# A change to a kernel

A Trainium2 kernel in Tile for eight cores. Each change is traced through the code before it is run; then its result is given, and at the end why.

## The inputs

From the reference program:

~~~python
D_MODEL = 1024
BATCH = 1
SEQ = 512
DEPTH = 1
HEAD_DIM = 64
N_HEADS_NSA = 8
N_KV_NSA = 2
GROUP_NSA = N_HEADS_NSA // N_KV_NSA
N_HEADS_FOX = 8
MIX_WIDTH = (N_HEADS_NSA + N_HEADS_FOX) * HEAD_DIM
NSA_Q_W = N_HEADS_NSA * HEAD_DIM
NSA_KV_W = N_KV_NSA * HEAD_DIM
FOX_W = N_HEADS_FOX * HEAD_DIM
PROJ_SIZES = (NSA_Q_W, NSA_KV_W, NSA_KV_W, NSA_KV_W, NSA_KV_W, NSA_KV_W, NSA_KV_W,
              3 * N_HEADS_NSA, FOX_W, FOX_W, FOX_W, N_HEADS_FOX)
IN_WIDTH = sum(PROJ_SIZES)
D_FF = 2816
D_PLE = 256
ROPE_THETA = 500000.0
ROT_DIM = HEAD_DIM // 4
CMP_BLOCK = 32
CMP_STRIDE = 16
CMP_HIDDEN = 256
SEL_BLOCK = 64
SEL_TOPK = 16
WINDOW = 512
NSA_Q_BLOCK = 32
FOX_Q_BLOCK = 128
FORCED_SCORE = 1e6
EPS = 1e-6
NEG = -1e30
kernel_name = 'hybrid_nsa_fox_macaron_ple'
~~~

The reference program's inputs, by name, type and shape, before any split over the cores:

~~~text
x: bfloat16 [1, 512, 1024]
p: bfloat16 [1, 1, 512, 256]
ffn1_norm: bfloat16 [1, 1024]
ffn1_wg: bfloat16 [1, 1024, 2816]
ffn1_wu: bfloat16 [1, 1024, 2816]
ffn1_wd: bfloat16 [1, 2816, 1024]
mix_norm: bfloat16 [1, 1024]
w_in: bfloat16 [1, 1024, 2848]
b_forget: bfloat16 [1, 8]
q_norm_nsa: bfloat16 [1, 64]
k_norm_cmp: bfloat16 [1, 64]
k_norm_slc: bfloat16 [1, 64]
k_norm_win: bfloat16 [1, 64]
cmp_pos_k: bfloat16 [1, 32, 64]
cmp_pos_v: bfloat16 [1, 32, 64]
cmp_k_w1: bfloat16 [1, 2048, 256]
cmp_k_w2: bfloat16 [1, 256, 64]
cmp_v_w1: bfloat16 [1, 2048, 256]
cmp_v_w2: bfloat16 [1, 256, 64]
q_norm_fox: bfloat16 [1, 64]
k_norm_fox: bfloat16 [1, 64]
out_norm_nsa: bfloat16 [1, 512]
out_norm_fox: bfloat16 [1, 512]
w_out: bfloat16 [1, 1024, 1024]
ffn2_norm: bfloat16 [1, 1024]
ffn2_wg: bfloat16 [1, 1024, 2816]
ffn2_wu: bfloat16 [1, 1024, 2816]
ffn2_wd: bfloat16 [1, 2816, 1024]
ple_gate_norm: bfloat16 [1, 1024]
ple_w_gate: bfloat16 [1, 1024, 1024]
ple_w_proj: bfloat16 [1, 256, 1024]
ple_norm: bfloat16 [1, 1024]
~~~

## The kernel

This version passes the check below. Parts that the changes do not touch are left out, as marked.

~~~python
import numpy as np
import ml_dtypes
import concourse.bass as bass
from concourse import mybir
BF = mybir.dt.bfloat16
F16 = mybir.dt.float16
F32 = mybir.dt.float32
I32 = mybir.dt.int32
AF = mybir.ActivationFunctionType
ALU = mybir.AluOpType
AX = mybir.AxisListType
GROUPS = [list(range(8))]
# ... lines 13 to 190 left out
def _consts():
# ... lines 192 to 199 left out
    cb = np.concatenate([-eye, np.ones((128, 128)), causal, np.triu(np.ones((128, 128))), blk, 0.25 * eye, mcq], 1)
# ... lines 201 to 204 left out
    cos = np.ones((128, 512))
# ... lines 206 to 211 left out
        cos[o + 8:o + 16] = np.cos(ang)
        sin[o:o + 8] = np.sin(ang)
        sin[o + 8:o + 16] = -np.sin(ang)
    c16 = np.concatenate([eye, perm, eye[:, 64:128], perm[:, 64:128], cos, sin], 1).astype(np.float16)
    return cb, c16
def kernel(tc, ins, outs):
    nc = tc.nc
    EN = mybir.EngineType
    V, A, P, T, S = nc.vector, nc.scalar, nc.gpsimd, nc.tensor, nc.sync
    cb_np, c16_np = _consts()
    cb_d = nc.inline_tensor(cb_np, name="cbf")
    c16_d = nc.inline_tensor(c16_np, name="c16d")
    idb_d = nc.inline_tensor(np.eye(128).astype(ml_dtypes.bfloat16), name="idb")
    pid = S.partition_id()
    out = outs[0][0]
    with tc.sbuf_pool(name="wp", bufs=1) as wp, tc.sbuf_pool(name="sp", bufs=1) as sp, \
            tc.sbuf_pool(name="tp", bufs=2) as tp, tc.psum_pool(name="ps", bufs=1) as pp, \
            tc.manual_schedule(engines={EN.PE, EN.Activation, EN.DVE}):
        rot = [0]
        def psum(shape, dt=F32, bank=None):
            if bank is None:
                bank = rot[0]
                rot[0] = (rot[0] + 1) % 8
# ... lines 235 to 251 stand in the diff
        def load_ffn(nm, chunks, dma, between=None):
            wg = wp.tile([128, 8, 352], BF, name=nm + "g")
            wu = wp.tile([128, 8, 352], BF, name=nm + "u", tag="fu")
            wd = wp.tile([128, 3, 1024], BF, name=nm + "d", tag="fd")
            gv = ins[nm + "_wg"][0].rearrange("(t p) c -> p t c", p=128)
            uv = ins[nm + "_wu"][0].rearrange("(t p) c -> p t c", p=128)
            n = 8 // chunks
            for c in range(chunks):
                if between and c == chunks // 2:
                    between()
                dma(out=wg[:, c * n:(c + 1) * n, :], in_=gv[:, c * n:(c + 1) * n, :])
                dma(out=wu[:, c * n:(c + 1) * n, :], in_=uv[:, c * n:(c + 1) * n, :])
            dv = ins[nm + "_wd"][0]
            dma(out=wd[:, 0:2, :], in_=dv[0:256, :].rearrange("(t p) c -> p t c", p=128))
            dma(out=wd[0:96, 2, :], in_=dv[256:352, :])
            return wg, wu, wd
        f1 = load_ffn("ffn1", 4, S.dma_start, between=lambda: load_x((2, 3)))
        S.dma_start(out=cb[:], in_=cb_d[:, :])
        x64 = wp.tile([64, 1024], BF, name="x64")
        S.dma_start(out=x64[:], in_=ins["x"][0][bass.ds(pid * 64, 64), :])
        def gain_cols(nm, dma=S.dma_start):
            g = wp.tile([128, 8], BF, name="gc_" + nm)
            dma(out=g[:], in_=ins[nm][0, :].rearrange("(t p) -> p t", p=128))
            return g
        gmix = gain_cols("mix_norm")
        w = ins["w_in"][0]
        win = wp.tile([128, 8, 708], BF, name="win")
        def wpiece(col, src, n):
            S.dma_start(out=win[:, :, col:col + n], in_=src.rearrange("(t p) c -> p t c", p=128))
# ... lines 281 to 295 left out
        c16 = wp.tile([128, c16_np.shape[1]], F16, name="c16")
        S.dma_start(out=c16[:], in_=c16_d[:, :])
        id16, perm, shift, shiftp = c16[:, 0:128], c16[:, 128:256], c16[:, 256:320], c16[:, 320:384]
        cos2, sin2 = c16[:, 384:896], c16[:, 896:1408]
        gh = wp.tile([128, 3], BF, name="gh")
        for i, (a, b) in enumerate((("q_norm_nsa", "q_norm_fox"), ("k_norm_slc", "k_norm_fox"), ("k_norm_win", None))):
            for o, nm in ((0, a), (64, b)):
                if nm:
                    S.dma_start(out=gh[o:o + 64, i:i + 1], in_=ins[nm][0, :].rearrange("(p o) -> p o", o=1))
        gkc = wp.tile([32, 64], BF, name="gkc")
        S.dma_start(out=gkc[0:31, :], in_=ins["k_norm_cmp"][0, :].partition_broadcast(31))
        bfg = wp.tile([128, 1], BF, name="bfg")
        S.dma_start(out=bfg[:], in_=ins["b_forget"][0, bass.ds(pid, 1)].partition_broadcast(128))
        w1t = wp.tile([128, 2, 16, 256], BF, name="w1t", tag="w1")
        w1 = {"k": w1t[:, 0], "v": w1t[:, 1]}
        S.dma_start(out=w1["k"], in_=ins["cmp_k_w1"][0].rearrange("(j p) c -> p j c", p=128))
        NOSYNC = mybir.DependencyInfo(mybir.DependencyClass.NoSync, mybir.DependencyReason.DATA)
        tables = {"cur": None, "users": []}
        def preload(name):
            i = A.preload_act_table_set(name)
            for u in tables["users"]:
                tc.add_manual_dep(i.ins, u.ins.name, NOSYNC, reason="act table order")
            tables["cur"], tables["users"] = i, []
        def act(o, i_, func, **kw):
            i = A.activation(o, i_, func, **kw)
            if tables["cur"] is not None:
# ... lines 322 to 350 stand in the diff
            tg = f"rq{shape[0]}_{shape[1]}"
            y = tp.tile(shape, F32, name="rqy", tag=tg)
            act(y[:], v, AF.Ln, bias=eps_t[0:shape[0], :], scale=scale)
            act(y[:], y[:], AF.Exp, scale=-0.5)
            return y
        def scaled_and_ss(hps, gain, mat, odt=F32, between=None):
            ss = psum([128, 64])
            hg = tp.tile([128, 8, 64], odt, name="hg", tag="hg" if odt == F32 else "hgb")
            sq = tp.tile([128, 512], BF, name="sq")
            for c, (h, d0, n) in enumerate(hps):
                A.activation(sq[:, d0 * 64:(d0 + n) * 64], h, AF.Square)
                V.tensor_tensor(hg[:, d0:d0 + n, :], h.rearrange("p (d t) -> p d t", d=n), bc(gain[:, d0:d0 + n], 2, [128, n, 64]), op=ALU.mult)
                for d in range(d0, d0 + n):
                    mm(ss[:], mat, sq[:, d * 64:(d + 1) * 64], d == 0, d == 7)
                if between:
                    between(c, hg)
            return hg, ss
        def normed(hps, gain, odt, nm, mat=None, scale=1.0 / 1024, parts=(8,)):
            hg, ss = scaled_and_ss(hps, gain, ones if mat is None else mat)
            R = rsqrt(ss[:], scale, [128, 64])
            res = []
            d = 0
            for i, n in enumerate(parts):
                a = sp.tile([128, n, 64], odt, name=f"{nm}_{i}")
                V.tensor_tensor(a[:], hg[:, d:d + n, :], bc(R[:], 1, [128, n, 64]), op=ALU.mult)
                res.append(a)
# ... lines 377 to 393 stand in the diff
            def up(ft, d, h=None):
                m = FT[ft]
                for k, wt in ((0, wg), (1, wu)):
                    if (ft, k) not in gu:
                        gu[ft, k] = psum([128, 512])
# ... lines 399 to 441 stand in the diff
                for d in range(4, 8):
                    up(0, d)
# ... lines 444 to 491 stand in the diff
            lo = sp.tile([128, 512], BF, name=nm + "lo")
            for h, d0, n in hs:
                sl = slice(d0 * 64, (d0 + n) * 64)
                A.copy(hi[:, sl], h)
                V.tensor_tensor(lo[:, sl], h, hi[:, sl], op=ALU.subtract)
            return [hi, lo]
        preload("natural_log_exp_and_others")
        warm = wp.tile([128, 640], BF, name="warm")
        P.memset(warm[:, 0:512], 0.0)
        P.memset(warm[:, 512:640], 1.0)
        def heat(n):
            o = psum([128, 512])
            for _ in range(n):
                mm(o[:], warm[:, 0:128], warm[:, 0:512], True, True)
        gf1f = wp.tile([128, 8], F32, name="gf1f")
        P.tensor_copy(gf1f[:], gf1[:])
# ... lines 508 to 527 stand in the diff
            rl = tp.tile([128, 4], F32, name="rl")
            V.tensor_copy(rh[:], rx[:])
            V.tensor_tensor(rl[:], rx[:], rh[:], op=ALU.subtract)
            for k, r in enumerate((rh, rl)):
# ... lines 532 to 539 stand in the diff
        xo = sp.tile([128, 512], BF, name="xo")
        def own_x():
            pt = psum([128, 8, 64], BF)
# ... lines 543 to 553 stand in the diff
        P.memset(cosA[64:128, :], 1.0)
        P.tensor_copy(sinA[0:64, :], sin2[0:64, :])
        P.memset(sinA[64:128, :], 0.0)
        ghf = sp.tile([128, 3], F32, name="ghf")
        P.tensor_scalar(ghf[:, 0:1], gh[:, 0:1], 0.125, None, op0=ALU.mult)
        P.tensor_copy(ghf[:, 1:2], gh[:, 1:2])
        P.memset(ghf[64:128, 2:3], 1.0)
        P.tensor_copy(ghf[0:64, 2:3], gh[0:64, 2:3])
        ctab = wp.tile([128, 3, 512], F16, name="ctab")
        stab = wp.tile([128, 3, 512], F16, name="stab")
        for g in range(3):
            P.tensor_scalar(ctab[:, g, :], (cosA[:] if g < 2 else cos2), ghf[:, g:g + 1], None, op0=ALU.mult)
            P.tensor_scalar(stab[:, g, :], (sinA[:] if g < 2 else sin2), ghf[:, g:g + 1], None, op0=ALU.mult)
        bfc = sp.tile([128, 1], F32, name="bfc")
        P.tensor_copy(bfc[:], bfg[:])
        vv = sp.tile([128, 4, 3, 65], BF, name="vv")
        P.memset(vv[:, :, :, 64:65], 1.0)
        vcm = sp.tile([32, 65], BF, name="vcm")
        P.memset(vcm[:], 1.0)
        aF = sp.tile([128, 8, 512], F16, name="aF", tag="xT")
        cps_ = []
        for d in range(8):
            cps_.append(V.tensor_copy(aF[:, d, :].rearrange("p (r t) -> p r t", r=8), aT[d]))
        SYNC = mybir.DependencyInfo(mybir.DependencyClass.Sync, mybir.DependencyReason.DATA)
        def gated(**kw):
            i = S.dma_start(**kw)
            tc.add_manual_dep(i.ins, cps_[7].ins.name, SYNC, reason="load behind the exchange")
            return i
        w2, pos = {}, {}
        for s in ("k", "v"):
            pos[s] = wp.tile([128, 16], BF, name="pos" + s)
            gated(out=pos[s][:], in_=ins[f"cmp_pos_{s}"][0].rearrange("(j a) d -> (a d) j", a=2))
            if s == "v":
                gated(out=w1[s], in_=ins["cmp_v_w1"][0].rearrange("(j p) c -> p j c", p=128))
        for s in ("k", "v"):
            w2[s] = wp.tile([128, 2, 64], BF, name="w2" + s)
            gated(out=w2[s][:], in_=ins[f"cmp_{s}_w2"][0].rearrange("(j p) c -> p j c", p=128))
        gout = wp.tile([128, 8], BF, name="gout")
        gated(out=gout[0:64, :], in_=ins["out_norm_nsa"][0, :].rearrange("(r p) -> p r", p=64))
        gated(out=gout[64:128, :], in_=ins["out_norm_fox"][0, :].rearrange("(r p) -> p r", p=64))
        wo = wp.tile([128, 8, 1024], BF, name="wo", tag="wo")
        gated(out=wo[0:64], in_=ins["w_out"][0][0:512, :].rearrange("(r p) c -> p r c", p=64))
        gated(out=wo[64:128], in_=ins["w_out"][0][512:1024, :].rearrange("(r p) c -> p r c", p=64))
        gf2 = gain_cols("ffn2_norm", gated)
        f2 = load_ffn("ffn2", 1, gated)
        gpl = gain_cols("ple_gate_norm", gated)
        gpn = gain_cols("ple_norm", gated)
        wpp = wp.tile([128, 2, 1024], BF, name="wpp")
        gated(out=wpp[:], in_=ins["ple_w_proj"][0].rearrange("(t p) c -> p t c", p=128))
        p64 = wp.tile([64, 256], BF, name="p64")
        gated(out=p64[:], in_=ins["p"][0, 0])
        G = [psum([128, 512]) for _ in range(4)]
        gbank = [(rot[0] - 4 + g) % 8 for g in range(4)]
        def proj(g, d):
            mm(G[g][:].rearrange("p (a b) -> p a b", a=8), win[:, d, g * 128:(g + 1) * 128], aT[d], d == 0, d == 7)
# ... lines 609 to 611 left out
        qkT = sp.tile([128, 3, 512], F16, name="qkT")
        kcp = {k: sp.tile([128, 16, 32], BF, name="kcp" + k) for k in ("k", "v")}
        for s in ("k", "v"):
            P.tensor_copy(kcp[s][:, :, 31], pos[s][:])
        def gatherb(eng, s, lo, hi, src, first):
            for half in range(2):
                v = src[lo:hi, :].rearrange("p (n j two) -> p j n two", two=2, j=8)
                eng(kcp[s][lo:hi, 8 * half:8 * half + 8, 0:31], v[:, :, half:half + 31, first])
# ... lines 620 to 624 left out
        def pst(name, shape, dt=F32):
            ps_[name] = psum(shape, dt, bank=tasks[name]["bank"])
            return ps_[name]
        shared = {"R0": "snd1", "R1": "snd2", "R2": "rcv1", "zs0": "rcv2"}
        def sbt(name, shape, dt=F32):
            sb_[name] = sp.tile(shape, dt, name=name, **({"tag": shared[name]} if name in shared else {}))
            return sb_[name]
        MMC = 0.000513
        def cp(name):
            return A.copy if tasks[name]["eng"] == "ACT" else V.tensor_copy
        for g in range(4):
# ... lines 636 to 641 left out
            def f_zs(g=g):
                A.copy(sbt(f"zs{g}", [128, 512], F16)[:], G[g][:])
            task(f"zs{g}", "ACT", 0.48, [f"G{g}"], f_zs, frees=[f"G{g}"])
            for nm, dt, tab in (("sq", BF, None), ("t1", F16, ctab), ("t2", F16, stab)):
                def f_m(g=g, nm=nm, dt=dt, tab=tab):
                    z = sb_[f"zs{g}"]
                    V.tensor_tensor(sbt(f"{nm}{g}", [128, 512], dt)[:], z[:], z[:] if tab is None else tab[:, g, :], op=ALU.mult)
                task(f"{nm}{g}", "DVE", 0.335, [f"zs{g}"], f_m)
            def f_ss(g=g):
                mm(pst(f"ss{g}", [128, 512])[:], blk, sb_[f"sq{g}"][:], True, True)
            task(f"ss{g}", "PE", 0.27, [f"sq{g}"], f_ss, alloc="M")
            def f_ro(g=g):
                o = pst(f"ro{g}", [128, 512])
                mm(o[:], id16, sb_[f"t1{g}"][:], True, False)
                mm(o[:], perm, sb_[f"t2{g}"][:], False, True)
            task(f"ro{g}", "PE", 0.53, [f"t1{g}", f"t2{g}"], f_ro, alloc="M")
            def f_rl(g=g):
                act(sbt(f"R{g}", [128, 512])[:], ps_[f"ss{g}"][:], AF.Ln, bias=eps_t[:], scale=1.0 / 64)
            task(f"rl{g}", "ACT", 0.57, [f"ss{g}"], f_rl, frees=[f"ss{g}"])
            def f_re(g=g):
                act(sb_[f"R{g}"][:], sb_[f"R{g}"][:], AF.Exp, scale=-0.5)
            task(f"re{g}", "ACT", 0.52, [f"rl{g}"], f_re)
            def f_qk(g=g):
                m = 128 if g < 2 else 64
                V.tensor_tensor(qkT[0:m, g, :], ps_[f"ro{g}"][0:m, :], sb_[f"R{g}"][0:m, :], op=ALU.mult)
            task(f"qk{g}", "DVE", 0.6, [f"re{g}", f"ro{g}"], f_qk, frees=[f"ro{g}"])
        def f_lo():
            o = pst("lo", [64, 512])
            mm(o[:], shift, sb_["t12"][:], True, False)
            mm(o[:], shiftp, sb_["t22"][:], False, True)
        task("lo", "PE", 0.53, ["t12", "t22"], f_lo, alloc="M")
        task("kku", "ACT", 0.52, ["ro2"], lambda: gatherb(cp("kku"), "k", 64, 128, ps_["ro2"], 1), frees=["ro2"], alt=("DVE", 0.65))
        task("kkl", "DVE", 0.65, ["lo"], lambda: gatherb(cp("kkl"), "k", 0, 64, ps_["lo"], 0), frees=["lo"], alt=("ACT", 0.52))
        task("kvu", "ACT", 0.52, ["G3"], lambda: gatherb(cp("kvu"), "v", 64, 128, G[3], 1), frees=["G3"], alt=("DVE", 0.65))
        task("kvl", "DVE", 0.65, ["G3"], lambda: gatherb(cp("kvl"), "v", 0, 64, G[3], 0), frees=["G3"], alt=("ACT", 0.52))
        gafl = sp.tile([128, 4, 4], F32, name="gafl")
        for c in range(2):
            def f_vp(c=c):
                z = pst(f"vp{c}", [128, 2, 196])
                for i in range(2):
                    t = 2 * c + i
                    for d in range(8):
                        mm(z[:, i, :], aF[:, d, t * 128:(t + 1) * 128], win[:, d, 512:708], d == 0, d == 7)
# ... lines 685 to 688 left out
            def f_vv(c=c):
                A.copy(vv[:, 2 * c:2 * c + 2, :, 0:64], ps_[f"vp{c}"][:, :, 0:192].rearrange("p t (a b) -> p t a b", a=3))
            task(f"vv{c}", "ACT", 0.37, [f"vp{c}"], f_vv, frees=[f"vp{c}"])
        def split3(x, nm):
            c3 = sbt(nm, [128, 4, 3], BF)
            res = sp.tile([128, 4], F32, name=nm + "r")
# ... lines 695 to 720 left out
        def sigm(nm, src, shape, us, deps, frees=()):
            task(nm + "0", "DVE", us, deps, lambda: V.tensor_scalar(sbt(nm, shape)[:], src(), -40.0, None, op0=ALU.max), frees=frees)
            task(nm + "1", "ACT", us, [nm + "0"], lambda: act(sb_[nm][:], sb_[nm][:], AF.Exp, scale=-1.0))
            task(nm + "2", "ACT", us, [nm + "1"], lambda: act(sb_[nm][:], sb_[nm][:], AF.Ln, bias=1.0))
            task(nm + "3", "ACT", us, [nm + "2"], lambda: act(sb_[nm][:], sb_[nm][:], AF.Exp, scale=-1.0))
        sigm("sg", lambda: gafl[:, :, 0:3], [128, 4, 3], 0.1, ["gf0", "gf1"])
        nmx = sp.tile([128, 3, 4], F32, name="nmx")
        prs = sp.tile([128, 3, 1280], BF, name="prs", tag="xsb")
        pqs = [sp.tile([128, 1280], BF, name=f"pqs{k}", tag=tg) for k, tg in enumerate(("snd0", "rcv0", "hid"))]
        oab = sp.tile([128, 4, 2, 64], BF, name="oab")
        acc = sp.tile([128, 4, 64], F32, name="oacc")
# ... lines 732 to 738 left out
        def merge_tasks(u, dep):
            O = lambda: ps_["O" + u]
            if u == "f":
                task("m2f", "DVE", 0.09, [dep], lambda: V.reciprocal(sbt("rcf", [128, 4])[:], O()[:, :, 64]))
                task("m4f", "DVE", 0.335, ["m2f"], lambda: V.tensor_tensor(oab[:, :, 1, :], O()[:, :, 0:64], bc(sb_["rcf"][:], 2, [128, 4, 64]), op=ALU.mult), frees=["Of"])
# ... lines 744 to 747 left out
            task("m3" + u, "DVE", 0.07, ["m2" + u, "sg3"], lambda: V.tensor_tensor(sb_["rc" + u][:], sb_["sg"][:, :, k], sb_["rc" + u][:], op=ALU.mult))
            def f4():
                merged.append(u)
                r = bc(sb_["rc" + u][:], 2, [128, 4, 64])
                if len(merged) == 1:
                    V.tensor_tensor(acc[:], O()[:, :, 0:64], r, op=ALU.mult)
                else:
                    t2 = tp.tile([128, 4, 64], F32, name="t2m")
                    V.tensor_tensor(t2[:], O()[:, :, 0:64], r, op=ALU.mult)
                    if len(merged) == 2:
                        P.tensor_tensor(acc[:], acc[:], t2[:], op=ALU.add)
                    else:
                        V.tensor_tensor(oab[:, :, 0, :], acc[:], t2[:], op=ALU.add)
            task("m4" + u, "DVE", 0.5, ["m3" + u], f4, frees=["O" + u])
        for u in "swf":
            ui = units[u][2]
            for i in range(4):
# ... lines 765 to 768 left out
                def fA(u=u, i=i, n=n, key=key):
                    qT, kT, ui = units[u]
                    z = pst("A" + key, [128, 512])
                    mm(z[:, 0:n], qT[:, i * 128:(i + 1) * 128], kT[:, 0:n], True, False)
                    if u == "f":
                        mm(z[:, 0:n], ones[0:3, :], sb_["crow"][:, 0:n], False, False)
                    mm(z[:, n - 128:n], ident, cmask, False, True)
                task("A" + key, "PE", (n * (2 if u == "f" else 1) + 128) * MMC, ["qk0", "qk2" if u == "w" else "qk1"] + (["crow"] if u == "f" else []), fA, alloc="S")
                def fr(i=i, n=n, key=key, ui=ui):
                    V.tensor_reduce(nmx[:, ui, i:i + 1], ps_["A" + key][:, 0:n], axis=AX.X, op=ALU.max, negate=True)
                task("r" + key, "DVE", 0.067 + n * 0.00104, ["A" + key], fr)
                def fB(i=i, n=n, key=key, ui=ui, pr=pr):
                    act(pr, ps_["A" + key][:, 0:n], AF.Exp, bias=nmx[:, ui, i:i + 1])
                task("B" + key, "ACT", 0.145 + n * 0.000826, ["r" + key], fB, frees=["A" + key])
                def fC(i=i, key=key, pr=pr):
                    o = pst("C" + key, [128, 512], BF)
                    for j in range(i + 1):
                        T.transpose(o[:, j * 128:(j + 1) * 128], pr[:, j * 128:(j + 1) * 128], ident)
# ... lines 787 to 790 left out
                def fD(u=u, i=i, ui=ui, pq=pq):
                    if i == 0:
                        pst("O" + u, [128, 4, 65])
                    for j in range(i + 1):
                        mm(ps_["O" + u][:, i, :], pq[:, j * 128:(j + 1) * 128], vv[:, j, ui, :], j == 0, j == i)
# ... lines 796 to 798 left out
        for si, s in enumerate("kv"):
            def f_h(si=si, s=s):
                if si == 0:
                    pst("hk", [128, 4, 32])
                for m in range(2):
                    for j in range(16):
                        mm(ps_["hk"][:, si * 2 + m, :], w1[s][:, j, m * 128:(m + 1) * 128], kcp[s][:, j, :], j == 0, j == 15)
            task("h" + s, "PE", 0.8, [f"k{s}u", f"k{s}l"] + (["hk"] if si else []), f_h, alloc=None if si else "M", ready=(2.5, 6.0)[si])
        def f_hb():
            posb = sp.tile([128, 4, 1], F32, name="posb")
            V.tensor_copy(posb[:], ps_["hk"][:, :, 31:32])
            V.tensor_tensor(sbt("hb", [128, 4, 31])[:], ps_["hk"][:, :, 0:31], posb[:].broadcast_to([128, 4, 31]), op=ALU.add)
            gated(out=wp_late(), in_=ins["ple_w_gate"][0].rearrange("(t p) c -> p t c", p=128))
        wpg = []
        def wp_late():
            wpg.append(wp.tile([128, 8, 1024], BF, name="wpg", tag="w1"))
# ... lines 815 to 817 left out
        task("hs", "POOL", 0.4, ["ht3"], lambda: P.tensor_tensor(sbt("hs", [128, 4, 31], BF)[:], sb_["ht"][:], sb_["hb"][:], op=ALU.mult))
        def f_cv():
            o = pst("cv", [32, 2, 64])
            for si, s in enumerate("kv"):
                for m in range(2):
                    mm(o[0:31, si, :], sb_["hs"][:, si * 2 + m, :], w2[s][:, m, :], m == 0, m == 1)
        task("cv", "PE", 0.15, ["hs"], f_cv, alloc="M")
        task("vcm", "ACT", 0.1, ["cv"], lambda: A.copy(vcm[0:31, 0:64], ps_["cv"][0:31, 1, :]), frees=["cv"])
        def f_kj():
            A.activation(sbt("kj", [32, 64])[0:31, :], ps_["cv"][0:31, 0, :], AF.Square, accum_out=sbt("ks", [32, 1])[0:31, :])
        task("kj", "ACT", 0.2, ["cv"], f_kj)
        task("kr1", "ACT", 0.19, ["kj"], lambda: act(sbt("kr", [32, 1])[0:31, :], sb_["ks"][0:31, :], AF.Ln, bias=eps_t[0:31, :], scale=1.0 / 64))
        task("kr2", "ACT", 0.1, ["kr1"], lambda: act(sb_["kr"][0:31, :], sb_["kr"][0:31, :], AF.Exp, scale=-0.5))
        task("kcn", "DVE", 0.2, ["kr2"], lambda: V.scalar_tensor_tensor(sbt("kcn", [32, 64], F16)[0:31, :], ps_["cv"][0:31, 0, :], sb_["kr"][0:31, :], gkc[0:31, :], op0=ALU.mult, op1=ALU.mult), frees=["cv"])
        task("kt", "PE", 0.05, ["kcn"], lambda: T.transpose(pst("kt", [64, 32], F16)[:, 0:31], sb_["kcn"][0:31, :], id16[0:31, 0:31]), alloc="M")
        task("ktc", "DVE", 0.08, ["kt"], lambda: V.tensor_copy(sbt("kcmT", [64, 31], F16)[:], ps_["kt"][:, 0:31]), frees=["kt"])
        def f_sc():
            sc = pst("sc", [128, 4, 31])
            mm(sc[:].rearrange("p a b -> p (a b)"), ident, mcq, True, False)
            for i in range(4):
                mm(sc[:, i, :], qkT[0:64, 0, i * 128:(i + 1) * 128], sb_["kcmT"][:], False, i == 3)
# ... lines 839 to 842 left out
        task("pcn", "ACT", 0.2, ["xc"], lambda: act(sbt("pcn", [128, 4, 31], BF)[:], sb_["xc"][:], AF.Exp))
        def f_ptc():
            o = pst("ptc", [32, 512], BF)
            for i in range(4):
                T.transpose(o[0:31, i * 128:(i + 1) * 128], sb_["pcn"][:, i, :], ident)
        task("ptc", "PE", 0.22, ["pcn"], f_ptc, alloc="M")
        task("pcc", "DVE", 0.33, ["ptc"], lambda: cp("pcc")(sbt("pc", [32, 512], BF)[0:31, :], ps_["ptc"][0:31, :]), frees=["ptc"], alt=("ACT", 0.48))
        def f_oc():
            o = pst("Oc", [128, 4, 65])
            for i in range(4):
                mm(o[:, i, :], sb_["pc"][0:31, i * 128:(i + 1) * 128], vcm[0:31, :], True, True)
        task("Oc", "PE", 0.22, ["pcc", "vcm"], f_oc, alloc="O")
        merge_tasks("c", "Oc")
        for item in SCHEDULE.split():
            n, eng, bank = item.split(":")
            assert eng == tasks[n]["eng"] or eng == tasks[n]["alt"][0]
            tasks[n]["eng"] = eng
            tasks[n]["bank"] = (int(bank) + gbank[0]) % 8 if bank else None
        for item in SCHEDULE.split():
            tasks[item.split(":")[0]]["fn"]()
        pt = psum([128, 512], BF)
        for t in range(4):
# ... lines 865 to 889 stand in the diff
        pTt = sp.tile([128, 2, 64], BF, name="pTt")
        V.tensor_copy(pTt[:], ptp[:])
        ep = psum([128, 512])
        for d in range(8):
            for i in range(2):
                mm(ep[:, d * 64:(d + 1) * 64], wpp[:, i, d * 128:(d + 1) * 128], pTt[:, i, :], i == 0, i == 1)
# ... lines 896 to 907 stand in the diff
                    mm(zgs[c][:, d * 64:(d + 1) * 64], wpg[0][:, k, (c * nd + d) * 128:(c * nd + d + 1) * 128], a[:, k, :], k == 0, k == 7)
        a3, ss = scaled_and_ss(h3, gpl, ones, BF)
        R3 = rsqrt(ss[:], 1.0 / 1024, [128, 64])
        preload("exp_and_others")
        for c in range(NC_):
            gate(c, range(8), a3)
        outr = out.rearrange("(r p) f -> p r f", p=64)
        zr, tz, oss = [], [], []
        h3of = {d: (h, (d - d0) * 64) for h, d0, n in h3 for d in range(d0, d0 + n)}
        for c in range(NC_):
            zr.append(sp.tile([128, nd, 64], F32, name=f"zr{c}"))
            V.tensor_tensor(zr[c][:], zgs[c][:].rearrange("p (a b) -> p a b", a=nd), bc(R3[:], 1, [128, nd, 64]), op=ALU.mult)
            act(zr[c][:], zr[c][:], AF.Tanh, scale=0.5)
        for c in range(NC_):
            ge = tp.tile([128, nd * 64], F32, name="ge")
            V.scalar_tensor_tensor(ge[:], zr[c][:].rearrange("p a b -> p (a b)"), 1.0, e[:, c * nd:(c + 1) * nd, :].rearrange("p a b -> p (a b)"), op0=ALU.add, op1=ALU.mult)
# ... lines 924 to 930 stand in the diff
            A.copy(os_[:], pt[:].rearrange("p a b -> p (a b)"))
            oss.append(os_)
        w_ = nd * 128
        ogs = [sp.tile([64, 8, w_], BF, name=f"og{c}", tag=("snd0", "rcv0", "ag2", "xsb")[c]) for c in range(NC_)]
        with tc.collective(replica_groups=GROUPS, shared_outs=[g[:] for g in ogs], sems=NC_) as cc:
            incs = [cc.remote_dma_broadcast_einops(ogs[c][:], oss[c][:], remote_sem=cc.sems[c], repeat="R p f -> S p R f") for c in range(NC_)]
            for c in range(NC_):
                cc.wait_inc(cc.sems[c], incs[c], acquire=[ogs[c][:]])
        for c in range(NC_):
            S.dma_start(out=outr[:, :, c * w_:(c + 1) * w_], in_=ogs[c][:])
~~~

## The check

Each version is built for the chip and then run in the instruction-level simulator with its race detector on. The run must end, and the outputs must be finite and agree with the reference within bounds. A version can fail by a data race, a semaphore race, a deadlock, NaN or inf, wrong values, a read of memory that it has not written, or a refusal by the build. The simulator fills memory that was never written with NaN and refuses most reads of bytes that still belong to an earlier tile. Tile gives a tile its slot at its first write; tiles of one tag take their slots in the order in which the code first writes them, while other ready work may be reordered; a deadlock over slots is found when the kernel is built.

## Change 1, to the kernel above

~~~diff
--- before.py
+++ after.py
@@ -235,17 +235,18 @@
             return pp.tile(shape, dt, name="ps", tag=f"ps{bank}")
         def mm(o, l, r, start, stop):
             return T.matmul(o, l, r, start=start, stop=stop)
-        gf1 = wp.tile([128, 8], BF, name="gc_f1")
-        S.dma_start(out=gf1[:], in_=ins["ffn1_norm"][0, :].rearrange("(t p) -> p t", p=128))
-        ident = wp.tile([128, 128], BF, name="idbs")
-        S.dma_start(out=ident[:], in_=idb_d[:, :])
-        ident = ident[:]
         x_sb = sp.tile([128, 4, 1024], BF, name="x_sb", tag="xsb")
         xv = ins["x"][0].rearrange("(t p) c -> p t c", p=128)
         def load_x(ts):
             for t in ts:
                 S.dma_start(out=x_sb[:, t, :], in_=xv[:, t, :])
-        load_x((0, 1))
+        ident = wp.tile([128, 128], BF, name="idbs")
+        gf1 = wp.tile([128, 8], BF, name="gc_f1")
+        load_x((0,))
+        S.dma_start(out=ident[:], in_=idb_d[:, :])
+        load_x((1,))
+        S.dma_start(out=gf1[:], in_=ins["ffn1_norm"][0, :].rearrange("(t p) -> p t", p=128))
+        ident = ident[:]
         cb = wp.tile([128, cb_np.shape[1]], BF, name="cb")
         negid, ones, cmask, triu, blk, qident = [cb[:, i * 128:(i + 1) * 128] for i in range(6)]
         mcq = cb[:, 768:892]
@@ -322,29 +323,8 @@
                 tc.add_manual_dep(i.ins, tables["cur"].ins.name, NOSYNC, reason="act table order")
             tables["users"].append(i)
             return i
-        cnt = [0]
-        def newton(v, shape):
-            cnt[0] += 1
-            tg = f"nw{shape[0]}_{shape[1]}"
-            y = tp.tile(shape, F32, name="nwy", tag=tg + "y")
-            a = tp.tile(shape, F32, name="nwa", tag=tg + "a")
-            yi = y[:].bitcast(I32)
-            V.tensor_scalar(yi, v.bitcast(I32), 1, None, op0=ALU.logical_shift_right)
-            V.tensor_scalar(yi, yi, -1.0, MAGIC, op0=ALU.mult, op1=ALU.add)
-            for _ in range(3):
-                V.scalar_tensor_tensor(a[:], y[:], -0.5, y[:], op0=ALU.mult, op1=ALU.mult)
-                V.tensor_tensor(a[:], a[:], v, op=ALU.mult)
-                V.scalar_tensor_tensor(y[:], a[:], 1.5, y[:], op0=ALU.add, op1=ALU.mult)
-            return y
         def bc(ap, axis, shape):
             return ap.unsqueeze(axis).broadcast_to(shape)
-        def sigmoid(x, shape, nm):
-            y = sp.tile(shape, F32, name=nm)
-            V.tensor_scalar(y[:], x, -40.0, None, op0=ALU.max)
-            act(y[:], y[:], AF.Exp, scale=-1.0)
-            act(y[:], y[:], AF.Ln, bias=1.0)
-            act(y[:], y[:], AF.Exp, scale=-1.0)
-            return y
         eps_t = wp.tile([128, 1], F32, name="eps_t")
         P.memset(eps_t[:], EPS)
         def rsqrt(v, scale, shape):
@@ -377,17 +357,22 @@
                 d += n
             return res
         AGP = (2, 2, 4)
-        def gather(a, nm):
+        def gather(a, nm, row=None):
             nch = len(a)
             recv = [sp.tile([128, 8, a[c].shape[1] * 64], a[0].dtype, name=f"{nm}r{c}", tag=f"ag{c}") for c in range(nch)]
-            with tc.collective(replica_groups=GROUPS, shared_outs=[r[:] for r in recv], sems=nch) as cc:
+            rrow = [] if row is None else [sp.tile([128, 8, 64], F32, name=nm + "row", tag="R1")]
+            with tc.collective(replica_groups=GROUPS, shared_outs=[r[:] for r in recv + rrow], sems=nch + len(rrow)) as cc:
                 incs = [cc.remote_dma_broadcast_einops(recv[c][:], a[c][:].rearrange("p d t -> p (d t)"),
                                                        remote_sem=cc.sems[c], repeat="R p f -> S p R f") for c in range(nch)]
-                for c in range(nch):
-                    cc.wait_inc(cc.sems[c], incs[c], acquire=[recv[c][:]])
-            return [recv[c][:, :, i * 64:(i + 1) * 64] for c in range(nch) for i in range(a[c].shape[1])]
+                for r in rrow:
+                    incs.append(cc.remote_dma_broadcast_einops(r[:], row, remote_sem=cc.sems[nch], repeat="R p f -> S p R f"))
+                for c, r in enumerate(recv + rrow):
+                    cc.wait_inc(cc.sems[c], incs[c], acquire=[r[:]])
+            if rrow:
+                nm = rrow[0][:].rearrange("p r t -> p (r t)")
+            return ([recv[c][:, :, i * 64:(i + 1) * 64] for c in range(nch) for i in range(a[c].shape[1])], nm)
         FT = [128, 128, 96]
-        def ffn(rhs, wts, resid, nm, colR=None, hooks=()):
+        def ffn(rhs, wts, resid, nm, colR, hooks=()):
             wg, wu, wd = wts
             hid = sp.tile([128, 3, 512], BF, name=nm + "hid", tag="hid")
             gu = {}
@@ -399,43 +384,54 @@
                     r = rhs[d]
                     o = gu[ft, k][0:m, :]
                     if h is not None:
-                        o, r = o[:, h * 256:(h + 1) * 256], r[:, h * 256:(h + 1) * 256]
-                    elif len(r.shape) == 3:
-                        o = o.rearrange("p (a b) -> p a b", a=8)
+                        o = o[:, h * 256:(h + 1) * 256]
+                        r = r[:, h * 256:(h + 1) * 256] if len(r.shape) == 2 else r[:, h * 4:(h + 1) * 4, :]
+                    if len(r.shape) == 3:
+                        o = o.rearrange("p (a b) -> p a b", b=64)
                     mm(o, wt[:, d, ft * 128:ft * 128 + m], r, d == 0, d == 7)
-            def glu(ft):
+            def glu(ft, h=None):
                 m = FT[ft]
-                g, u = gu[ft, 0][0:m, :], gu[ft, 1][0:m, :]
-                if colR is not None:
-                    gr = tp.tile([128, 512], F32, name="gr", tag="rq128_512")
-                    V.tensor_tensor(gr[0:m, :], g, colR[0:m, :], op=ALU.mult)
-                    g = gr[0:m, :]
-                th = tp.tile([128, 512], F32, name="th")
-                act(th[0:m, :], g, AF.Tanh, scale=0.5)
-                if colR is not None:
-                    ur = tp.tile([128, 512], F32, name="ur", tag="hg")
-                    V.tensor_tensor(ur[0:m, :], u, colR[0:m, :], op=ALU.mult)
-                    u = ur[0:m, :]
-                s = tp.tile([128, 512], F32, name="sl")
-                V.scalar_tensor_tensor(s[0:m, :], th[0:m, :], 1.0, g, op0=ALU.add, op1=ALU.mult)
-                V.tensor_tensor(hid[0:m, ft, :], s[0:m, :], u, op=ALU.mult)
-            if nm != "f1":
-                preload("exp_and_others")
+                cs = slice(0, 512) if h is None else slice(h * 256, (h + 1) * 256)
+                g, u, R = gu[ft, 0][0:m, cs], gu[ft, 1][0:m, cs], colR[0:m, cs]
+                gr = tp.tile([128, 512], F32, name="gr", tag="rq128_512")[0:m, cs]
+                th = tp.tile([128, 512], F32, name="th")[0:m, cs]
+                ur = tp.tile([128, 512], F32, name="ur", tag="hg")[0:m, cs]
+                s = tp.tile([128, 512], F32, name="sl")[0:m, cs]
+                V.tensor_tensor(gr, g, R, op=ALU.mult)
+                act(th, gr, AF.Tanh, scale=0.5)
+                V.tensor_tensor(ur, u, R, op=ALU.mult)
+                V.tensor_tensor(s, ur, gr, op=ALU.mult)
+                V.scalar_tensor_tensor(hid[0:m, ft, cs], th, 1.0, s, op0=ALU.add, op1=ALU.mult)
             if nm == "f1":
-                hooks[2]((0, 1))
-                for d in range(8):
-                    if d == 4:
-                        hooks[2]((2, 3))
-                        hooks[3]()
-                    up(0, d, 0)
-                    up(1, d, 0)
-                for d in range(8):
+                trans, rms, rowR, own_x = hooks
+                trans((0, 1))
+                for fts in ((0, 1), (2,)):
+                    for d in range(4):
+                        for ft in fts:
+                            up(ft, d, 0)
+                trans((2, 3))
+                rms()
+                for ds_ in ((4, 5), (6, 7)):
+                    for fts in ((0, 1), (2,)):
+                        for d in ds_:
+                            for ft in fts:
+                                up(ft, d, 0)
+                for d in range(4):
                     up(0, d, 1)
-                hooks[0]()
-                glu(0)
+                rowR()
+                for ft in range(3):
+                    glu(ft, 0)
+                for d in range(4, 8):
+                    up(0, d, 1)
+                glu(0, 1)
                 for d in range(8):
                     up(1, d, 1)
+                glu(1, 1)
+                for d in range(8):
+                    up(2, d, 1)
+                glu(2, 1)
             else:
+                preload("exp_and_others")
                 for d in range(4):
                     up(0, d)
                     up(1, d)
@@ -444,48 +440,58 @@
                 glu(0)
                 for d in range(4, 8):
                     up(1, d)
-            glu(1)
-            for d in range(8):
-                up(2, d)
-            glu(2)
-            if True:
-                preload("natural_log_exp_and_others")
-            parts = (4, 2, 2)
-            home = [(c, i, n) for c, n in enumerate(parts) for i in range(n)]
-            send = [sp.tile([128, 8, n, 64], BF, name=f"{nm}s{c}", tag=f"snd{c}") for c, n in enumerate(parts)]
-            recv = [sp.tile([128, 8, n * 64], BF, name=f"{nm}v{c}", tag=f"rcv{c}") for c, n in enumerate(parts)]
-            for ds_ in (range(0, 6), range(6, 8)):
-                os_ = {d: psum([128, 512]) for d in ds_}
-                for fts in ((0, 1), (2,)):
-                    for d in ds_:
-                        for ft in fts:
-                            m = FT[ft]
-                            mm(os_[d][:], wd[0:m, ft, d * 128:(d + 1) * 128], hid[0:m, ft, :], ft == 0, ft == 2)
-                        if ft == 2:
-                            ov = os_[d][:].rearrange("p (r t) -> p r t", r=8)
-                            dst = send[home[d][0]][:, :, home[d][1], :]
-                            if d % 2 == 0:
-                                A.copy(dst, ov)
-                            else:
-                                V.tensor_copy(dst, ov)
-            for f in hooks[1:2]:
-                f()
-            heat(3 - 2 * len(hooks[1:2]))
-            with tc.collective(replica_groups=GROUPS, shared_outs=[r[:] for r in recv], sems=len(parts)) as cc:
+                glu(1)
+                for h in range(2):
+                    for d in range(8):
+                        up(2, d, h)
+                    glu(2, h)
+            preload("natural_log_exp_and_others")
+            send = [sp.tile([128, 8, 2, 64], BF, name=f"{nm}s{c}", tag=("snd0", "snd1", "snd2", "ag0")[c]) for c in range(4)]
+            recv = [sp.tile([128, 8, 128], BF, name=f"{nm}v{c}", tag=("rcv0", "rcv1", "rcv2", "ag1")[c]) for c in range(4)]
+            def evac(d, o):
+                ov = o[:].rearrange("p (r t) -> p r t", r=8)
+                dst = send[d // 2][:, :, d % 2, :]
+                if d >= 6:
+                    A.copy(dst[:, 0:4], ov[:, 0:4])
+                    V.tensor_copy(dst[:, 4:8], ov[:, 4:8])
+                elif d % 2 == 0:
+                    A.copy(dst, ov)
+                else:
+                    V.tensor_copy(dst, ov)
+            def down(o, d, ft):
+                m = FT[ft]
+                mm(o[:], wd[0:m, ft, d * 128:(d + 1) * 128], hid[0:m, ft, :], ft == 0, ft == 2)
+            os_ = {d: psum([128, 512]) for d in range(4)}
+            for d in range(4):
+                for ft in range(2):
+                    down(os_[d], d, ft)
+            for d in range(4):
+                down(os_[d], d, 2)
+                evac(d, os_[d])
+            for d in range(4, 8):
+                o = psum([128, 512])
+                for ft in range(3):
+                    down(o, d, ft)
+                evac(d, o)
+            if nm == "f1":
+                own_x()
+            else:
+                heat(2)
+            with tc.collective(replica_groups=GROUPS, shared_outs=[r[:] for r in recv], sems=4) as cc:
                 incs = [cc.remote_dma_broadcast_einops(recv[c][:], send[c][:].rearrange("p r n t -> p r (n t)"),
-                                                       remote_sem=cc.sems[c], rearrange="R p S f -> S p R f") for c in range(len(parts))]
-                for c in range(len(parts)):
+                                                       remote_sem=cc.sems[c], rearrange="R p S f -> S p R f") for c in range(4)]
+                for c in range(4):
                     cc.wait_inc(cc.sems[c], incs[c], acquire=[recv[c][:]])
             hs = []
-            d0 = 0
-            for c, n in enumerate(parts):
-                h = psum([128, n * 64])
+            for c in range(4):
+                if c % 2 == 0:
+                    hh = psum([128, 256])
+                h = hh[:, c % 2 * 128:c % 2 * 128 + 128]
                 for i, rt in enumerate(resid):
-                    mm(h[:], ident, rt[:, d0 * 64:(d0 + n) * 64], i == 0, False)
-                for s in range(8):
-                    mm(h[:], qident, recv[c][:, s, :], False, s == 7)
-                hs.append((h[:], d0, n))
-                d0 += n
+                    mm(h, ident, rt[:, c * 128:(c + 1) * 128], i == 0, False)
+                for r in range(8):
+                    mm(h, qident, recv[c][:, r, :], False, r == 7)
+                hs.append((h, 2 * c, 2))
             return hs
         def hilo(hs, nm):
             hi = sp.tile([128, 512], BF, name=nm + "hi")
@@ -508,20 +514,28 @@
         heat(4)
         xT = sp.tile([128, 8, 512], BF, name="xT", tag="xT")
         ssx = sp.tile([128, 4], F32, name="ssx")
-        def front(ts):
+        xbanks = []
+        def trans(ts):
             for t in ts:
+                xbanks.append(rot[0])
                 pt = psum([128, 8, 128], BF)
                 for d in range(8):
                     T.transpose(pt[:, d, :], x_sb[:, t, d * 128:(d + 1) * 128], ident)
-                if t == 1:
-                    for d in range(8):
+                def scaled(lo, hi):
+                    V.tensor_tensor(xT[:, lo:hi, t * 128:(t + 1) * 128], pt[:, lo:hi, :], bc(gf1[:, lo:hi], 2, [128, hi - lo, 128]), op=ALU.mult)
+                if t == 0:
+                    scaled(0, 4)
+                    scaled(4, 8)
+                elif t == 1:
+                    for d in range(4):
                         A.activation(xT[:, d, t * 128:(t + 1) * 128], pt[:, d, :], AF.Copy, scale=gf1f[:, d:d + 1])
+                    scaled(4, 8)
                 else:
-                    V.tensor_tensor(xT[:, :, t * 128:(t + 1) * 128], pt[:], bc(gf1[:], 2, [128, 8, 128]), op=ALU.mult)
-        def rms():
-            for t in range(4):
+                    scaled(0, 8)
+            for t in ts:
                 junk = tp.tile([128, 1024], BF, name="junk", tag="sl")
                 A.activation(junk[:], x_sb[:, t, :], AF.Square, accum_out=ssx[:, t:t + 1])
+        def rms():
             rx = rsqrt(ssx[:], 1.0 / 1024, [128, 4])
             preload("exp_and_others")
             rh = tp.tile([128, 4], BF, name="rh")
@@ -532,8 +546,8 @@
                 V.tensor_tensor(drx[:, k], bc(ident, 1, [128, 4, 128]), bc(r[:], 2, [128, 4, 128]), op=ALU.mult)
         drx = tp.tile([128, 2, 4, 128], BF, name="drx", tag="th")
         R1 = sp.tile([128, 512], F32, name="R1", tag="R1")
-        def after_up():
-            rp = psum([128, 512])
+        def rowR():
+            rp = psum([128, 512], bank=xbanks[2])
             for k in range(2):
                 mm(rp[:], warm[:, 512:640], drx[:, k].rearrange("p a b -> p (a b)"), k == 0, k == 1)
             A.copy(R1[:], rp[:])
@@ -543,11 +557,11 @@
             for d in range(8):
                 T.transpose(pt[:, d, :], x64[:, d * 128:(d + 1) * 128], ident[0:64, 0:64])
             V.tensor_copy(xo[:], pt[:].rearrange("p d t -> p (d t)"))
-        h1 = ffn([xT[:, d, :] for d in range(8)], f1, [xo], "f1", colR=R1, hooks=(after_up, own_x, front, rms))
+        h1 = ffn([xT[:, d, :] for d in range(8)], f1, [xo], "f1", R1, (trans, rms, rowR, own_x))
         a1 = normed(h1, gmix, F16, "a1", parts=AGP)
         h1hl = hilo(h1, "h1")
         heat(8)
-        aT = gather(a1, "a1")
+        aT, _ = gather(a1, "a1")
         cosA = wp.tile([128, 512], F16, name="cosA")
         sinA = wp.tile([128, 512], F16, name="sinA")
         P.tensor_copy(cosA[0:64, :], cos2[0:64, :])
@@ -865,25 +879,40 @@
             T.transpose(pt[:, t * 128:(t + 1) * 128], oab[:, t].rearrange("p a b -> p (a b)"), ident)
         oT = sp.tile([128, 8, 64], BF, name="oT")
         A.copy(oT[:].rearrange("p a b -> p (a b)"), pt[:])
-        heat(7)
+        heat(4)
         om = sp.tile([128, 8, 64], BF, name="om")
         with tc.collective(replica_groups=GROUPS, shared_outs=[om[:]], sems=1) as cc:
             inc = cc.remote_dma_broadcast_einops(om[:], oT[:], remote_sem=cc.sems[0], rearrange="R p S f -> S p R f")
             cc.wait_inc(cc.sems[0], inc, acquire=[om[:]])
         (mx,) = normed([(om[:].rearrange("p a b -> p (a b)"), 0, 8)], gout, F16, "mx", mat=blk, scale=1.0 / 512)
-        h2 = []
-        for c in range(2):
-            hp = psum([128, 256])
-            mm(hp[:], ident, h1hl[0][:, c * 256:(c + 1) * 256], True, False)
-            mm(hp[:], ident, h1hl[1][:, c * 256:(c + 1) * 256], False, False)
-            for d in range(4):
+        h2, a2 = [], []
+        ss2 = psum([128, 64])
+        sq2 = tp.tile([128, 512], BF, name="sq")
+        def ss_add(c):
+            h, d0, n = h2[c]
+            for d in range(d0, d0 + n):
+                mm(ss2[:], ones, sq2[:, d * 64:(d + 1) * 64], d == 0, d == 7)
+        d0 = 0
+        for c, n in enumerate(AGP):
+            hp = psum([128, n * 64])
+            for i in range(2):
+                mm(hp[:], ident, h1hl[i][:, d0 * 64:(d0 + n) * 64], i == 0, False)
+            for d in range(n):
                 for r in range(8):
-                    mm(hp[:, d * 64:(d + 1) * 64], wo[:, r, (c * 4 + d) * 128:(c * 4 + d + 1) * 128], mx[:, r, :], False, d == 3 and r == 7)
-            h2.append((hp[:], c * 4, 4))
-        a2 = normed(h2, gf2, F16, "a2", parts=AGP)
+                    mm(hp[:, d * 64:(d + 1) * 64], wo[:, r, (d0 + d) * 128:(d0 + d + 1) * 128], mx[:, r, :], False, d == n - 1 and r == 7)
+            h2.append((hp[:], d0, n))
+            a = sp.tile([128, n, 64], BF, name=f"a2_{c}")
+            V.tensor_tensor(a[:], hp[:].rearrange("p (d t) -> p d t", d=n), bc(gf2[:, d0:d0 + n], 2, [128, n, 64]), op=ALU.mult)
+            A.activation(sq2[:, d0 * 64:(d0 + n) * 64], hp[:], AF.Square)
+            a2.append(a)
+            if c:
+                ss_add(c - 1)
+            d0 += n
+        ss_add(2)
+        R2 = rsqrt(ss2[:], 1.0 / 1024, [128, 64])
         h2hl = hilo(h2, "h2")
-        heat(8)
-        a2T = gather(a2, "a2")
+        heat(5)
+        a2T, R2row = gather(a2, "a2", R2[:])
         ptp = psum([128, 2, 64], BF)
         for i in range(2):
             T.transpose(ptp[:, i, :], p64[:, i * 128:(i + 1) * 128], ident[0:64, 0:64])
@@ -896,12 +925,13 @@
         gpnh = sp.tile([128, 8], F32, name="gpnh")
         V.tensor_scalar(gpnh[:], gpn[:], 0.5, None, op0=ALU.mult)
         (e,) = normed([(ep[:], 0, 8)], gpnh, F32, "e")
-        h3 = ffn(a2T, f2, h2hl, "f2")
+        h3 = ffn(a2T, f2, h2hl, "f2", R2row)
         NC_ = 4
         nd = 8 // NC_
-        zgs = []
+        zgs, zbank = [], []
         def gate(c, ks_, a):
             if len(zgs) <= c:
+                zbank.append(rot[0])
                 zgs.append(psum([128, nd * 64]))
             for d in range(nd):
                 for k in ks_:
@@ -924,7 +954,7 @@
             of = tp.tile([128, nd * 64], BF, name="of")
             h, o = h3of[c * nd]
             V.tensor_tensor(of[:], ge[:], h[:, o:o + nd * 64], op=ALU.add)
-            pt = psum([64, nd, 128], BF)
+            pt = psum([64, nd, 128], BF, bank=zbank[c - 1] if c else None)
             for d in range(nd):
                 T.transpose(pt[:, d, :], of[:, d * 64:(d + 1) * 64], ident)
             os_ = sp.tile([64, nd * 128], BF, name=f"os{c}")
~~~

### Trace

1. The diff, hunk by hunk.
 - Loads: the DMA order of `x_sb`, `ident` and `gf1` changes.
 - `newton` and `sigmoid` go.
 - `gather` gains an optional F32 row under tag `R1`, one more semaphore, and a tuple return.
 - `up` and `glu` take halves, and `colR` becomes mandatory.
 - The f1 loop is reordered.
 - The down projection uses four chunks under tags `snd0..2`+`ag0` and `rcv0..2`+`ag1`. `hh` packs two sums into one bank.
 - `front` becomes `trans`, with `xbanks`. `rowR` takes a fixed bank.
 - h2 is built in parts 2, 2, 4 with unnormalised BF `a2`, and R2 is sent along.
 - The final `pt` uses `zbank`.

2. Loads. `load_x((0,))` runs after `x_sb` and `xv` exist. `ident[:]` is used as a DMA target before `ident = ident[:]`, and `gf1` is filled before `gf1f`. Tile orders the readers by data. For the removed functions, the printed callers use `rsqrt` and `sigm`, so no printed use is left.

3. f1 PSUM banks, counting `heat(4)` as bank 0. `trans((0,1))` takes 1 and 2. The `gu` tiles are first asked for in the order (0,0),(0,1),(1,0),(1,1), giving 3..6, then (2,0),(2,1), giving 7 and 0. `trans((2,3))` takes 1 and 2, so `xbanks[2]` = 1. Does `rp` in bank 1 hit a live tile? Its predecessor is t=2's `pt`, whose only reader is `scaled(0, 8)`, earlier in the code. Down tiles d=0..3 take 3..6 and d=4..7 take 7,0,1,2. By then `glu(2, 1)` has read the last `gu`, and `A.copy(R1[:], rp[:])` has read bank 1. `own_x` gets 3 after `evac(0)`, and `hh` gets 4 and 5. Every bank's first writes follow code order.

4. Written bits in `gu`. `up(0,0,1)` starts a group in the bank that holds half 0; the start clears the bits of the whole bank. Is half 0 still accumulating? Its loops ran d=0..3, then (4,5), then (6,7), all before `up(0, d, 1)`. By the Trainium skill's PSUM page only bits are cleared and the data stay, so `glu(ft, 0)` reads complete sums. For ft=1 and ft=2 the second half starts later still. In f2, `up(2, d, 0)` runs all eight d before half 1 starts.

5. Collision on the bank: `glu(0,0)` reads columns 0..255 between `up(0,3,1)` and `up(0,4,1)`. It is one tile, and Tile serialises two engines on a bank within a tensor. The order is PE, then DVE, then PE, with no cycle. The same holds for the split `evac` on d=6,7 and for ACT and DVE sharing `pt` at t=1.

6. Data before `rowR` and `glu`. `ssx` columns 0..3 are written in both `trans` calls before `rms`. `drx` is written in `rms`, read in `rowR`, and the `th` tiles under its tag come afterwards. `xT` columns 0..255 are complete for half 0, and columns 256..511 come from t=2,3 before half 1. `rms` loads `exp_and_others` before the first Tanh, and the Ln in `rms` precedes that load. The next `preload("natural_log_exp_and_others")` follows the last `glu`.

7. `glu` arithmetic. `s` = (uR)(gR) and `hid` = (th+1)s. The old form was ((th+1)·gR)·(uR), the same product. Each DVE instruction has at most one PSUM input. For ft=2 all slices stop at row 96, and `down` reads `hid[0:96]`.

8. Shapes in `up` for f2: r is [128,8,64]. A half gives r [128,4,64], and o of 256 columns splits with b=64 into 4×64. The full width gives 8×64. f1's 2-D r takes the other branch, so the shapes match.

9. Tags `ag0` and `ag1`. First writers of `ag0` run f1s3, a1r0, a2r0, f2s3; `ag1` runs f1v3, a1r1, a2r1, f2v3. Could f2s3 be written while the up matmuls still read a2r0? Its first write is `evac(6)`, after every `up` in PE order and with `hid` depending on them, so the release can happen. f2v3 is a remote target; peers need this core's slot, and it is declared in `shared_outs`, the route by which `rcv0` is also handed over after other tiles. Sizes: 8·2·64·2 = 2048 bytes, equal to a1r0's 8·128·2. `snd0` and `rcv0` still carry `og` tiles of 8·256·2 = 4096, so no tag grows.

10. The row. `R2[:]` is [128,64] F32, and the target is [128,8,64] = 2048 bytes, the size of `R1`. Does the scheduled `R1` collide? `shared` sends that name to tag `snd2`, so tag `R1` holds only f1's tile, last read by f1's `glu(2, 1)`. Semaphores: nch=3, sems=4, the row uses `cc.sems[3]`, and the enumerate over `recv + rrow` waits index 3 on `incs[3]`. The reshape gives token order r·64+t, matching the matmul columns. The rq128_64 buffers alternate mx, R2, e, R3, so R2's reuse comes late and waits for the send. The first gather's string return goes into `_`.

11. h2. After the schedule, with G at g..g+3: `pt` is g+4, heat g+5, mx's `ss` g+6, `ss2` g+7, and hp g, g+1, g+2. Each hp starts with `i == 0` over all its columns and then accumulates. `ss_add` covers d 0,1 then 2,3 then 4..7, with start at 0 and stop at 7 in its own bank, each after its Square. Dropping R before the gather is restored by `colR`. BF `a2` carries rounding like the BF `xT` of f1, so no gross error follows.

12. `hh`. c=0 ends at r==7 before c=1 starts in the same bank. Cleared bits do no harm because c=0 has no later write. `resid` slices c·128 and the tuple (h, 2c, 2) agree with `send[d // 2]`. With nd=2, `h3of[c * nd]` has o=0 and 128 columns, which is in range.

13. Tail banks, with f2 starting at s. gu takes s..s+5, down takes s+6,s+7,s..s+5, heat s+6, `hh` s+7 and s, `ss` s+1, zgs s+2..s+5. The first `pt` takes s+6. Could the later ones overwrite h3 in s+7 or s? They use `zbank[0..2]` = s+2..s+4, whose tiles were all read in the preceding `zr` loop. h3 survives until `of` is formed.

14. Weighing: no fault was reached. The riskiest new access is the F32 row received into tag `R1`. It is closed by listing it in `shared_outs` and by `cc.wait_inc(cc.sems[c], incs[c], acquire=[r[:]])`. The `ag0`/`ag1` reuse comes next and closes through the order of `up` before `evac`. Left-out lines decide nothing found here. The forecast is that the check will be passed.

Verdict before the run: it passes the check (chance of passing: 85 in 100).

### Result

The version passed the check.

## Why change 1 passed

A near version deadlocked:

~~~text
concourse.bass_interp.DeadlockException: Deadlock detected!
Tile ps_1620 (needed by I-1621, InstMatmult from kernel.py::237) is waiting for a slot of tag 'ps0' of pool 'ps' (bufs=1); all of that tag's slots are held by ps_1502.
If the tiles on a line above must be live at the same time, raise bufs= for their tag or give some of them another tag.
Core 0, ins I-1622, InstMatmult from kernel.py::237 deadlocked waiting for instruction I-1621, InstMatmult from kernel.py::237 to start in instruction I-1622
Core 0, ins I-1623, InstMatmult from kernel.py::237 deadlocked waiting for instruction I-1622, InstMatmult from kernel.py::237 to start in instruction I-1623
[cut]
~~~

From that version to this one:

~~~diff
--- before.py
+++ after.py
@@ -485,10 +485,12 @@
             hs = []
             for c in range(4):
-                h = psum([128, 128])
+                if c % 2 == 0:
+                    hh = psum([128, 256])
+                h = hh[:, c % 2 * 128:c % 2 * 128 + 128]
                 for i, rt in enumerate(resid):
-                    mm(h[:], ident, rt[:, c * 128:(c + 1) * 128], i == 0, False)
+                    mm(h, ident, rt[:, c * 128:(c + 1) * 128], i == 0, False)
                 for r in range(8):
-                    mm(h[:], qident, recv[c][:, r, :], False, r == 7)
-                hs.append((h[:], 2 * c, 2))
+                    mm(h, qident, recv[c][:, r, :], False, r == 7)
+                hs.append((h, 2 * c, 2))
             return hs
         def hilo(hs, nm):
~~~

The delicate place is the PSUM bank budget at the tail of `ffn2`. Let s be the bank where f2's `gu` starts. Down tiles then end at s+5, `heat(2)` takes s+6, and `hh` takes s+7 and s. `ss` takes s+1 and the four `zgs` take s+2 to s+5. No bank of the still-needed h3 is requested, so `hh = psum([128, 256])`, made only when `c % 2 == 0`, holds the budget.

The near version gave each of four sums its own `psum([128, 128])`: s+7, s, s+1, s+2. Then `ss` took s+3 and `zgs` s+4 to s+7. The fourth `zgs` needed the bank of the first sum. That sum is last read by `V.tensor_tensor(of[:], ge[:], h[:, o:o + nd * 64], op=ALU.add)`, which stands on the vector engine behind the multiply reading `zgs[3]`. Each waited for the other.

Counting from `heat(4)` as bank 0 gives s = 1 in the near version, whose f1 sums also take four banks (in the passing version s = 7), so there s+7 is bank 0, matching the message's `ps0`. On that bank `zgs[3]` is the tile asked for next after the first sum, and the printed code makes 117 instructions and tiles between the two, which fits `ps_1502` as the first sum and `ps_1620` as `zgs[3]`. The deciding rule, one slot per tag with `bufs=1`, comes from the code and the message. Sharing a bank is sound because the first half's group ends at `r == 7` before the second starts; a start clears bits, not data, as the Trainium skill's PSUM page states.

The trace in hindsight. The forecast was right. Step 13 decided it: it counted `hh` at s+7 and s and `zgs` at s+2 to s+5, clear of h3. Step 12 closed the sharing of one bank. The trace did not say that separate banks would make the gate tiles wait on h3, and step 14 ranked the row under tag `R1` as riskiest. The bank counts assume that left-out lines make no unbanked `psum` call; the near version's `ps0` agrees with that count. The pass settles, for the build and simulator, the doubts over `ag0`, `ag1` and the row; the chip was not run.

To carry over. When a change alters how many tiles a rotating set of single-slot PSUM banks hands out, count the banks on to the last reader of each long-lived tile, and check that no tile which that reader waits for, directly or through engine order, lands in the same bank.
